# A change to a kernel

A Trainium2 kernel in Tile for eight cores. Each change is traced through the code before it is run; then its result is given, and at the end why.

## The inputs

From the reference program:

~~~python
D_MODEL = 2048
BATCH = 1
SEQ = 256
DEPTH = 1
D_FF = 5632
POOL_WINDOWS = (2, 4, 8, 16)
POOL_GROUPS = 4
POOL_GROUP_DIM = 256
POOL_WIDTH = POOL_GROUPS * POOL_GROUP_DIM
N_HEADS = 16
N_KV_GROUPS = 4
HEADS_PER_GROUP = N_HEADS // N_KV_GROUPS
HEAD_DIM = 128
Q_WIDTH = N_HEADS * HEAD_DIM
KV_WIDTH = N_KV_GROUPS * HEAD_DIM
CMP_BLOCK = 32
CMP_STRIDE = 16
CMP_HIDDEN = 256
SEL_BLOCK = 64
SEL_TOPK = 16
WINDOW = 512
NSA_Q_BLOCK = 64
N_NSA_BRANCHES = 3
FORCE_BONUS = 1000.0
IN_WIDTH = POOL_WIDTH + Q_WIDTH + 6 * KV_WIDTH + N_NSA_BRANCHES * N_HEADS + 2 * D_MODEL
RMS_EPS = 1e-6
kernel_name = 'hybrid_pool_nsa_macaron_block'
_drawn_inputs = setup_float32
def setup_float32(seed: int = 0) -> dict:
    key = jax.random.key(0)
    k = jax.random.split(key, 23)
    L = DEPTH
    f32 = jnp.float32
    def w(kk, shape, fan_in):
        return jax.random.normal(kk, shape, f32) * (fan_in ** -0.5)
    def gain(kk, shape):
        return 1.0 + 0.02 * jax.random.normal(kk, shape, f32)
    return {
        'x': jax.random.normal(k[0], (BATCH, SEQ, D_MODEL), f32),
        'ffn1_norm': gain(k[1], (L, D_MODEL)),
        'ffn1_w_gate': w(k[2], (L, D_MODEL, D_FF), D_MODEL),
        'ffn1_w_up': w(k[3], (L, D_MODEL, D_FF), D_MODEL),
        'ffn1_w_down': w(k[4], (L, D_FF, D_MODEL), D_FF),
        'mix_norm': gain(k[5], (L, D_MODEL)),
        'w_in': w(k[6], (L, D_MODEL, IN_WIDTH), D_MODEL),
        'pool_w': w(k[7], (L, POOL_GROUPS, POOL_GROUP_DIM, POOL_GROUP_DIM), POOL_GROUP_DIM),
        'pool_scale': gain(k[8], (L, POOL_WIDTH)),
        'cmp_pe_k': 0.1 * jax.random.normal(k[9], (L, CMP_BLOCK, HEAD_DIM), f32),
        'cmp_pe_v': 0.1 * jax.random.normal(k[10], (L, CMP_BLOCK, HEAD_DIM), f32),
        'cmp_k_w1': w(k[11], (L, CMP_BLOCK * HEAD_DIM, CMP_HIDDEN), CMP_BLOCK * HEAD_DIM),
        'cmp_k_w2': w(k[12], (L, CMP_HIDDEN, HEAD_DIM), CMP_HIDDEN),
        'cmp_v_w1': w(k[13], (L, CMP_BLOCK * HEAD_DIM, CMP_HIDDEN), CMP_BLOCK * HEAD_DIM),
        'cmp_v_w2': w(k[14], (L, CMP_HIDDEN, HEAD_DIM), CMP_HIDDEN),
        'w_pool_up': w(k[15], (L, POOL_WIDTH, D_MODEL), POOL_WIDTH),
        'w_nsa_up': w(k[16], (L, Q_WIDTH, D_MODEL), Q_WIDTH),
        'w_out': w(k[17], (L, D_MODEL, D_MODEL), D_MODEL),
        'ffn2_norm': gain(k[18], (L, D_MODEL)),
        'ffn2_w_gate': w(k[19], (L, D_MODEL, D_FF), D_MODEL),
        'ffn2_w_up': w(k[20], (L, D_MODEL, D_FF), D_MODEL),
        'ffn2_w_down': w(k[21], (L, D_FF, D_MODEL), D_FF),
        'final_norm': gain(k[22], (D_MODEL,)),
    }
def setup_float32(seed=0):
    import zlib
    import numpy as np
    out = dict(_drawn_inputs(seed))
    spreads = {}
    factors = {'ffn1_norm': 6.281,
     'mix_norm': 5.638,
     'pool_scale': 20.992,
     'cmp_pe_k': 111.962,
     'cmp_pe_v': 109.109,
     'ffn2_norm': 24.939,
     'final_norm': 22.712}
    for name, (base, spread) in spreads.items():
        noise = np.random.default_rng([zlib.crc32(name.encode()), seed]).standard_normal(out[name].shape)
        drawn = base * np.exp(spread * noise) if base else spread * noise
        out[name] = __import__('jax').numpy.asarray(drawn.astype(out[name].dtype))
    for name, factor in factors.items():
        out[name] = (out[name] * factor).astype(out[name].dtype)
    return out
def setup_inputs():
    return {k: jnp.asarray(v).astype(jnp.bfloat16) for k, v in setup_float32(0).items()}
~~~

## The kernel

This version passes the check below. Parts that the changes do not touch are left out, as marked.

~~~python
import ml_dtypes
import numpy as np
from concourse import bass, mybir
from concourse.replica_groups import get_cc_xor_peer_info, get_hbm_peer
BF = mybir.dt.bfloat16
F32 = mybir.dt.float32
ALU = mybir.AluOpType
AF = mybir.ActivationFunctionType
AX = mybir.AxisListType
ET = mybir.EngineType
D = 2048
KT = 16
FF = 704
NEG = -1e30
SCALE = 128 ** -0.5
EPS = 1e-6
WINS = (2, 4, 8, 16)
def input_shard_spec():
    r = ("core_a", "core_b", "hbm")
    return {
        "ffn1_w_gate": (None, None, r),
        "ffn1_w_up": (None, None, r),
# ... lines 23 to 58 left out
def kernel(tc, ins, outs):
    nc = tc.nc
    V, S, P, T = nc.vector, nc.scalar, nc.gpsimd, nc.tensor
# ... lines 62 to 69 left out
    with contextlib.ExitStack() as st:
        wp = st.enter_context(tc.sbuf_pool(name="wp", bufs=1))
        sp = st.enter_context(tc.sbuf_pool(name="sp", bufs=1))
        pp = st.enter_context(tc.psum_pool(name="pp", bufs=6))
        pq = st.enter_context(tc.psum_pool(name="pq", bufs=2))
        st.enter_context(tc.manual_schedule())
        def sb(shape, dt, name, tag=None):
            return sp.tile(shape, dt, name=name, tag=tag or name)
        def bank(name, dt=F32):
            return pp.tile([128, 512 if dt == F32 else 1024], dt, name=name, tag="ps")
        def small(name, dt=F32):
            return pq.tile([128, 512 if dt == F32 else 1024], dt, name=name, tag="sm")
        def mm(o, l, r, start, stop):
            return T.matmul(o, l, r, start=start, stop=stop, skip_group_check=True)
        H = (0, 1)
        bufA = [sb([128, 8, 384], BF, f"bufA_{h}") for h in H]
        bufB = [sb([128, 8, 258], BF, f"bufB_{h}") for h in H]
        kvr = [sb([128, 8, 128], BF, f"kvr_{h}") for h in H]
        ppr = [sb([128, 2, 32], F32, f"ppr_{h}") for h in H]
        def view(t, n):
            v = t[:].rearrange("p r f -> p (r f)")[:, :8 * n]
            return v.rearrange("p (r f) -> p r f", r=8)
        rs1 = [view(t, 256) for t in bufA]
        hr1 = [view(t, 258) for t in bufB]
        brc = [view(t, 384) for t in bufA]
        mrc = [view(t, 256) for t in bufB]
        hr2 = [view(t, 258) for t in bufA]
        rs2 = [view(t, 256) for t in bufB]
        frc = [view(t, 258) for t in bufA]
        shared = [t[:] for g in (bufA, bufB, kvr, ppr) for t in g]
        loads = []
        def after(i, j):
            tc.add_manual_dep(
                i.ins, j.ins.name,
                mybir.DependencyInfo(mybir.DependencyClass.Sync, mybir.DependencyReason.DATA),
                reason="load order",
            )
        gate = []
        def load(dst, src, window=3):
            i = nc.sync.dma_start(out=dst, in_=src)
            if gate:
                after(i, gate.pop())
            if len(loads) >= window:
                after(i, loads[-window])
            loads.append(i)
            return i
        const = sb([128, 417], BF, "const")
        xt = sb([128, 2, D], BF, "xt")
        g1r = sb([KT, 128], BF, "g1r")
        nc.scalar.dma_start(out=const[:], in_=const_d[:, :])
        nc.scalar.dma_start(out=g1r[:], in_=ins["ffn1_norm"][0].rearrange("(k p) -> k p", p=128))
        xv = ins["x"][0].rearrange("(h p) d -> p h d", p=128)
        def load_x(c):
            load(xt[:, :, 512 * c:512 * c + 512], xv[:, :, 512 * c:512 * c + 512])
        def load_gu(wg, wu, nm, tags, between=None):
            tiles = []
            for c in range(4):
                t = wp.tile([128, 4, 2 * FF], BF, name=f"{nm}_{c}", tag=tags[c])
                for a in range(2):
                    if between and (c, a) != (3, 1):
                        between(2 * c + a)
                    r = slice(512 * c + 256 * a, 512 * c + 256 * a + 256)
                    load(t[:, 2 * a:2 * a + 2, :FF], wg[0, r, :].rearrange("(k p) n -> p k n", p=128))
                    load(t[:, 2 * a:2 * a + 2, FF:], wu[0, r, :].rearrange("(k p) n -> p k n", p=128))
                tiles.append(t)
            return tiles
        def load_down(wd, nm, tags):
            tiles = []
            for c in range(3):
                t = wp.tile([128, 2, D], BF, name=f"{nm}_{c}", tag=tags[c])
                for a in range(2):
                    r = 256 * c + 128 * a
                    n = 128 if r < 640 else 64
                    load(t[:n, a, :1024], wd[0, r:r + n, :1024])
                    load(t[:n, a, 1024:], wd[0, r:r + n, 1024:])
                    tiles.append(t[:, a])
            return tiles
        gu1 = load_gu(ins["ffn1_w_gate"], ins["ffn1_w_up"], "gu1", ["ga", "gb", "gc", "gd"], lambda i: load_x({0: 0, 1: 1, 3: 2, 5: 3}[i]) if i in (0, 1, 3, 5) else None)
        xs = sb([128, 2, 256], BF, "xs")
        nc.sync.dma_start(out=xs[:], in_=xv[:, :, bass.ds(256 * pid, 256)])
# ... lines 150 to 163 left out
        w1 = wp.tile([128, KT, 512], BF, name="w1", tag="w1")
        wtm = wp.tile([128, KT, 304], BF, name="wtm", tag="wtm")
        w2 = [wp.tile([128, KT, 256], BF, name=f"w2_{i}", tag=("ga", "gb")[i]) for i in range(2)]
        win = ins["w_in"][0]
        def load_in(dst, c0, off, n, kk):
            if True:
                src = win[1024 * kk:1024 * kk + 1024, bass.ds(off, n)] if not isinstance(off, int) else \
                    win[1024 * kk:1024 * kk + 1024, off:off + n]
                load(dst[:, 8 * kk:8 * kk + 8, c0:c0 + n], src.rearrange("(k p) n -> p k n", p=128))
# ... lines 173 to 178 left out
        def loads_1():
            load_in(w1, 0, 1024 + 256 * pid, 256, 1)
            load_in(wtm, 0, off_b, 256, 0)
        cw1 = [wp.tile([128, KT, 256], BF, name=f"cw1_{i}", tag=("gc", "gd")[i]) for i in range(2)]
        cw2 = wp.tile([128, 2, 2, 128], BF, name="cw2", tag="cw2")
        pw = wp.tile([128, 2, 128], BF, name="pw", tag="pw")
        wpu = wp.tile([128, 8, 256], BF, name="wpu", tag="wd_2")
        wnu = wp.tile([128, KT, 256], BF, name="wnu", tag="wd_0")
        wo = wp.tile([128, KT, 256], BF, name="wo", tag="wd_1")
        def loads_2():
# ... lines 189 to 191 left out
            for i in range(2):
                for k in H:
                    load_in(w2[i], 0, 6192 + 2048 * i + 256 * pid, 256, k)
            for i, nm in enumerate(("k", "v")):
                for a in range(2):
                    load(cw1[i][:, 8 * a:8 * a + 8], ins[f"cmp_{nm}_w1"][0, 1024 * a:1024 * a + 1024].rearrange("(k p) n -> p k n", p=128))
# ... lines 198 to 209 left out
        one = const[:, 416:417]
        identf = sb([128, 128], F32, "identf")
        V.tensor_copy(out=identf[:], in_=ident)
        onesf = sb([128, 128], F32, "onesf")
        V.memset(onesf[:], 1.0)
        mhalf = sb([128, 1], F32, "mhalf")
        V.memset(mhalf[:], -0.5)
        def tofloat(src, n, name):
            t = sb([128, n], F32, name)
            V.tensor_copy(out=t[:], in_=src)
            return t
        hid1 = sb([128, 6, 256], BF, "hid1", tag="hid")
        P.memset(hid1[64:128, 5, :], 0.0)
        P.memset(wd1[5][64:128, :], 0.0)
        cc = st.enter_context(
            tc.collective(replica_groups=[list(range(8))], shared_outs=shared, sems=20)
        )
        sems = iter(cc.sems)
        def bcast(dst, src, **kw):
            s = next(sems)
            inc = cc.remote_dma_broadcast_einops(dst.bitcast(F32), src.bitcast(F32), remote_sem=s, **kw)
            cc.wait_inc(s, inc, acquire=[dst])
        mark = sb([128, 512], BF, "mark")
        def sent():
            return P.memset(mark[:], 0.0)
        def allgather(dst, src):
            bcast(dst, src, repeat="R p f -> S p R f")
        def alltoall(dst, src):
            bcast(dst, src, rearrange="R p S f -> S p R f")
        def pair(dst, src):
            s = next(sems)
            for arm in tc.SwitchCoreId([ET.Pool], n=128):
                peer = get_hbm_peer(arm.pa)
                d = dst[:, arm.logical % 2]
                cc.remote_dma_fused([
                    bass.RemoteDMATransfer(dma_engine_mask=m, srcs=[src], dsts=[bass.Dst(d, rid=rid, pnc=pnc, write_sem=s.sem)])
                    for m, rid, pnc in ((0x00FF, arm.pa.rid, arm.pa.pnc), (0xFF00, peer.peer_routing_id, peer.peer_pid))
                ])
            cc.wait_inc(s, 16, acquire=[dst[:]])
        def quad_exchange(dst, src):
            s = next(sems)
            for arm in tc.SwitchCoreId([ET.Pool], n=128):
                ln = arm.logical % 4
                todo = []
                for x in range(4):
# ... lines 255 to 272 left out
            cc.wait_inc(s, 16, acquire=[dst[:]])
        def rms_cols(ssq, name):
            a = sb([128, 1], F32, name + "_a")
            V.tensor_scalar(out=a[:], in0=ssq, scalar1=1.0 / D, scalar2=EPS, op0=ALU.mult, op1=ALU.add)
            b = sb([128, 1], F32, name + "_b")
            P.tensor_tensor(out=b[:], in0=a[:], in1=mhalf[:], op=ALU.pow)
            return b
        def rms_bcast(rstd, dst, name):
            dg = sb([128, 128], F32, name + "_dg")
            V.tensor_scalar(out=dg[:], in0=identf[:], scalar1=rstd[:, 0:1], scalar2=None, op0=ALU.mult)
            ps = small(name + "_ps")
            T.matmul(ps[:, :128], onesf[:], dg[:], start=True, stop=True)
            V.tensor_copy(out=dst, in_=ps[:, :128])
        def bc(ap, n, w):
            return ap.unsqueeze(1).to_broadcast([128, n, w])
        def joint(tiles, nm):
            t = wp.tile([128, KT, 128], BF, name=nm, tag="joint")
            def part(k0, n, eng):
                eng(
                    out=t[:, k0:k0 + n, :].rearrange("p k (a c) -> p k a c", a=2),
                    in_=tiles[k0 // 4][:, k0 % 4:k0 % 4 + n].rearrange("p k (a c) -> p k a c", a=2)[:, :, :, 640:704],
                )
            return t, part
        def wcol(tiles, k, i):
            kind, j = i
            if kind == "x":
                return j[:, k, :]
            t = tiles[k // 4][:, k % 4, :]
            if kind == "g":
                return t[:, 128 * j:128 * j + 128]
            return t[:, FF + 128 * j:FF + 128 * j + 128]
        xT = sb([128, KT, 256], BF, "xT", tag="xT")
        jt1, jpart1 = joint(gu1, "jt1")
        ssx = sb([128, 2, 4], F32, "ssx")
        junk = sb([128, 512], BF, "junk")
        gps = small("g1p", BF)
        T.transpose(gps[:, :KT], g1r[:, :], ident[:KT, :KT])
        g1f = sb([128, KT], F32, "g1f")
        V.tensor_copy(out=g1f[:], in_=gps[:, :KT])
        def xchunk(c):
            ps = small(f"xtp{c}", BF)
            for j in range(4):
                k = 4 * c + j
                for h in H:
                    T.transpose(ps[:, 256 * j + 128 * h:256 * j + 128 * h + 128], xt[:, h, 128 * k:128 * k + 128], ident)
            for j in range(4):
                k = 4 * c + j
                if j % 2 == 0:
                    V.tensor_scalar(out=xT[:, k, :], in0=ps[:, 256 * j:256 * j + 256], scalar1=g1f[:, k:k + 1], scalar2=None, op0=ALU.mult)
                else:
                    S.activation(out=xT[:, k, :], in_=ps[:, 256 * j:256 * j + 256], func=AF.Copy, scale=g1f[:, k:k + 1])
            for h in H:
                S.activation(out=junk[:], in_=xt[:, h, 512 * c:512 * c + 512], func=AF.Square, accum_out=ssx[:, h, c:c + 1])
        order1 = [5, 0, 1, 2, 3, 4]
        banks = {i: bank(f"f1_{i}") for i in order1}
        def f1mm(i, k):
            b = banks[i]
            if i < 5:
                mm(b[:, :256], wcol(gu1, k, ("g", i)), xT[:, k, :], k == 0, k == KT - 1)
                mm(b[:, 256:], wcol(gu1, k, ("u", i)), xT[:, k, :], False, k == KT - 1)
            else:
                mm(b[:, :256], wcol(gu1, k, ("x", jt1)), xT[:, k, :], k == 0, k == KT - 1)
        def f1evict(i):
            gs = sb([128, 2, 256], BF, f"gs1_{i}", tag=f"gs1_{i % 2}")
            si = sb([128, 256], BF, f"si1_{i}", tag=f"si1_{i % 2}")
            if i < 5:
                V.tensor_tensor(out=gs[:], in0=banks[i][:].rearrange("p (a b) -> p a b", a=2), in1=bc(rbc1[:], 2, 256), op=ALU.mult)
                S.activation(out=si[:], in_=gs[:, 0, :], func=AF.Silu)
                V.tensor_tensor(out=hid1[:, i, :], in0=gs[:, 1, :], in1=si[:], op=ALU.mult)
            else:
                V.tensor_tensor(out=gs[:64, 0, :], in0=banks[i][:64, :256], in1=rbc1[:64], op=ALU.mult)
                V.tensor_tensor(out=gs[:64, 1, :], in0=banks[i][64:128, :256], in1=rbc1[64:128], op=ALU.mult)
                S.activation(out=si[:64], in_=gs[:64, 0, :], func=AF.Silu)
                V.tensor_tensor(out=hid1[:64, i, :], in0=gs[:64, 1, :], in1=si[:64], op=ALU.mult)
        xchunk(0)
        for c in range(3):
            for a in range(2):
                jpart1(4 * c + 2 * a, 2, V.tensor_copy)
                for k in range(4 * c + 2 * a, 4 * c + 2 * a + 2):
                    for i in order1[1:] + order1[:1]:
                        f1mm(i, k)
                if a == 0:
                    xchunk(c + 1)
        ssq = sb([128, 2], F32, "ssq")
        V.tensor_reduce(out=ssq[:], in_=ssx[:], axis=AX.X, op=ALU.add)
        rbc1 = sb([128, 256], F32, "rbc1")
        for h in H:
            rms_bcast(rms_cols(ssq[:, h:h + 1], f"rx{h}"), rbc1[:, 128 * h:128 * h + 128], f"rx{h}")
        for a in range(2):
            jpart1(12 + 2 * a, 2, V.tensor_copy)
        for i in order1:
            for k in range(12, KT):
                f1mm(i, k)
            f1evict(i)
        gmf = tofloat(gm[:], 2, "gmf")
        g2f = tofloat(g2[:], 2, "g2f")
        pscf = tofloat(psc[:], 1, "pscf")
        yp1 = sb([128, 2, KT, 128], BF, "yp1", tag="xT")
        def d1mm(ps, j, m, k, h, first, last):
            mm(ps[:, 128 * j:128 * j + 128], wd1[k][:, 128 * m:128 * m + 128], hid1[:, k, 128 * h:128 * h + 128], first, last)
        def d1evict(h, b, ps, eng):
            eng(out=yp1[:, h, 4 * b:4 * b + 4, :].rearrange("p a b -> p (a b)"), in_=ps[:])
        def down1(h):
            todo = range(4)
            if h == 0:
                ps2 = [bank(f"d1_0{b}") for b in range(2)]
                for ks in (order1[:4], order1[4:]):
                    for b in range(2):
                        for j in range(4):
                            for k in ks:
                                d1mm(ps2[b], j, 4 * b + j, k, 0, j == 0 and k == order1[0], k == order1[5])
                        if ks[-1] == order1[5]:
                            d1evict(0, b, ps2[b], S.copy if b % 2 == 0 else V.tensor_copy)
                todo = range(2, 4)
            for b in todo:
                ps = bank(f"d1_{h}{b}")
                for j in range(4):
                    for k in order1:
                        d1mm(ps, j, 4 * b + j, k, h, k == order1[0], k == order1[5])
                d1evict(h, b, ps, V.tensor_copy if h == 0 and b % 2 == 1 else S.copy)
        def send1(h):
            alltoall(rs1[h], yp1[:, h].rearrange("p (s m) f -> p s (m f)", s=8))
        def sum8(src, name):
            a = sb([128, 4, 256], BF, name + "_a", tag="sum_a")
            V.tensor_tensor(out=a[:], in0=src[:, 0:4, :], in1=src[:, 4:8, :], op=ALU.add)
            b = sb([128, 2, 256], F32, name + "_b", tag="sum_b")
            V.tensor_tensor(out=b[:], in0=a[:, 0:2, :], in1=a[:, 2:4, :], op=ALU.add)
            c = sb([128, 256], F32, name + "_c", tag="sum_c")
            V.tensor_tensor(out=c[:], in0=b[:, 0, :], in1=b[:, 1, :], op=ALU.add)
            return c
        def share_a(hT, gf, name):
            pay = sb([128, 258], BF, name + "_pay")
            sq = sb([128, 2, 128], BF, name + "_sq")
            S.activation(out=sq[:], in_=hT[:], func=AF.Square)
            for m in range(2):
                V.tensor_scalar(out=pay[:, 128 * m:128 * m + 128], in0=hT[:, m, :], scalar1=gf[:, m:m + 1], scalar2=None, op0=ALU.mult)
            return pay, sq
        def share_b(ps_, dst, name):
            pay, sq = ps_
            ps = small(name + "_ss")
            for m in range(2):
                mm(ps[:, 0:1], sq[:, m, :], one, m == 0, m == 1)
            V.tensor_copy(out=pay[:, 256:258].bitcast(F32), in_=ps[:, 0:1])
            allgather(dst, pay[:])
        h1T = [sb([128, 2, 128], F32, f"h1T_{h}") for h in H]
        h2T = [sb([128, 2, 128], F32, f"h2T_{h}") for h in H]
        def resid1(h):
            c = sum8(rs1[h], f"s1_{h}")
            V.scalar_tensor_tensor(out=h1T[h][:], in0=c[:].rearrange("p (a b) -> p a b", a=2), scalar=0.5, in1=xrT[:, :, 128 * h:128 * h + 128], op0=ALU.mult, op1=ALU.add)
            return share_a(h1T[h], gmf, f"sh1_{h}")
        halfi = sb([128, 128], BF, "halfi")
        P.tensor_scalar(out=halfi[:], in0=ident, scalar1=0.5, scalar2=None, op0=ALU.mult)
        def resid1_pe(h):
            ps = small(f"s1_{h}")
            o = ps[:, :256]
            for r in range(8):
                mm(o, halfi[:], rs1[h][:, r, :], r == 0, False)
            mm(o.rearrange("p (a b) -> p a b", a=2), ident, xrT[:, :, 128 * h:128 * h + 128], False, True)
            v = o.rearrange("p (a b) -> p a b", a=2)
            r = share_a(v, gmf, f"sh1_{h}")
            S.copy(out=h1T[h][:], in_=v)
            return r
        def norm_a(src, name):
            q = sb([128, 1], F32, name + "_q")
            V.tensor_reduce(out=q[:], in_=src.bitcast(F32)[:, :, 128:129].rearrange("p r o -> p o r"), axis=AX.X, op=ALU.add)
            rt = rms_cols(q[:], name)
            dg = sb([128, 128], F32, name + "_dg")
            V.tensor_scalar(out=dg[:], in0=identf[:], scalar1=rt[:, 0:1], scalar2=None, op0=ALU.mult)
            return rt, dg
        def norm_b(ra, name):
            rt, dg = ra
            rb = sb([128, 128], F32, name + "_bc")
            ps = small(name + "_ps")
            T.matmul(ps[:, :128], onesf[:], dg[:], start=True, stop=True)
            V.tensor_copy(out=rb[:], in_=ps[:, :128])
            return rt, rb
        def kslice(t, k):
            return t[:, k // 2, 128 * (k % 2):128 * (k % 2) + 128]
# ... lines 451 to 459 left out
        V.tensor_copy(out=xrT[:].rearrange("p a b -> p (a b)"), in_=psx[:, :512])
# ... lines 461 to 471 left out
        def pj1(h):
            ps = bank(f"pj1_{h}")
            for m in (2, 3, 0, 1):
                for k in range(KT):
                    mm(ps[:, 128 * m:128 * m + 128], w1[:, k, 128 * m:128 * m + 128], kslice(hr1[h], k), k == 0, k == KT - 1)
            return ps
        def pj1_out(h, ps):
            rt, rb = nrm1[h]
            p3 = ps[:].rearrange("p (a b) -> p a b", a=4)
            V.tensor_tensor(out=kvs[h][:, 0:256].rearrange("p (a b) -> p a b", a=2), in0=p3[:, 2:4], in1=bc(rb[:], 2, 128), op=ALU.mult)
            V.tensor_tensor(out=qT[h][:], in0=p3[:, 0:2], in1=bc(rb[:], 2, 128), op=ALU.mult)
        def pjt(h):
            rt, rb = nrm1[h]
            ps2 = bank(f"pjt_{h}")
            for k in range(KT):
                mm(ps2[:, :304], kslice(hr1[h], k), wtm[:, k, :], k == 0, k == KT - 1)
            S.activation(out=kvs[h][:, 256:512], in_=ps2[:, 0:256], func=AF.Copy, scale=rt[:, 0:1])
            quad_exchange(kvr[h], kvs[h][:])
            rh = sb([128, 1], F32, f"rth_{h}")
            V.tensor_scalar(out=rh[:], in0=rt[:], scalar1=0.5, scalar2=None, op0=ALU.mult)
            gt = sb([128, 48], F32, f"gt_{h}")
            S.activation(out=gt[:], in_=ps2[:, 256:304], func=AF.Tanh, scale=rh[:, 0:1])
            V.tensor_scalar(out=gsel[h][:], in0=gt[:].rearrange("p (b n) -> p b n", b=3)[:, :, bass.ds(2 * vpid, 2)], scalar1=0.5, scalar2=0.5, op0=ALU.mult, op1=ALU.add)
        pj2bank = {}
        def pj2(h, a):
            rt, rb = nrm1[h]
            if a == 0:
                pj2bank[h] = bank(f"pj2_{h}")
            ps = pj2bank[h]
            for m in (2 * a, 2 * a + 1):
                for k in range(KT):
                    mm(ps[:, 128 * m:128 * m + 128], w2[m // 2][:, k, 128 * (m % 2):128 * (m % 2) + 128], kslice(hr1[h], k), k == 0, k == KT - 1)
            gl = sb([128, 2, 128], F32, f"gl_{h}{a}", tag=f"gl{a}")
            V.tensor_tensor(out=gl[:], in0=ps[:, 256 * a:256 * a + 256].rearrange("p (a b) -> p a b", a=2), in1=bc(rb[:], 2, 128), op=ALU.mult)
            S.activation(out=tg[h][:, 256 * a:256 * a + 256], in_=gl[:].rearrange("p a b -> p (a b)"), func=AF.Tanh, scale=0.5)
        HX = sb([128, 4, 16], F32, "HX")
        HB = sb([128, 4, 16], BF, "HB")
        bpay = [sb([128, 384], BF, f"bpay_{h}") for h in H]
        def cmp1(h):
            cx = sb([128, 2, 8, 16], BF, f"cx_{h}")
            for i in range(2):
                V.tensor_tensor(out=cx[:, i], in0=kvr[h][:, i].rearrange("p (c q) -> p c q", c=8), in1=bc(peT[:, i, :], 8, 16), op=ALU.add)
            ps = small(f"cp_{h}")
            for i in range(2):
                for m in range(2):
                    o = ps[:, 16 * i + 8 * m:16 * i + 8 * m + 8]
                    for p in range(16):
                        mm(o, cw1[i][:, p, 128 * m:128 * m + 128], cx[:, i, :, p], p == 0, p == 15)
            pps = sb([128, 32], F32, f"pps_{h}")
            V.tensor_copy(out=pps[:], in_=ps[:, :32])
            pair(ppr[h], pps[:])
        def poolmix(h):
            ps = small(f"pm_{h}")
            for j in range(2):
                o = ps[:, 128 * j:128 * j + 128]
                if h == 0:
                    mm(o, kvr[0][:, 6 + j], pmat[:, 0:128], True, True)
                else:
                    mm(o, kvr[0][:, 6 + j], pmat[:, 128:256], True, False)
                    mm(o, kvr[1][:, 6 + j], pmat[:, 256:384], False, True)
            pl = sb([128, 2, 128], BF, f"pl_{h}")
            S.copy(out=pl[:].rearrange("p a b -> p (a b)"), in_=ps[:, :256])
            ps2 = small(f"pa_{h}")
            for j in range(2):
                mm(ps2[:, :128], pw[:, j, :], pl[:, j, :], j == 0, j == 1)
            S.activation(out=bpay[h][:, 256:384], in_=ps2[:, :128], func=AF.Copy, scale=pscf[:, 0:1])
        def cmp2(h):
            n = 7 if h == 0 else 15
            a = [ppr[h][:, s].rearrange("p (g c) -> p g c", g=4) for s in range(2)]
            if h == 0:
                V.tensor_tensor(out=HX[:, :, 0:7], in0=a[0][:, :, 0:7], in1=a[1][:, :, 1:8], op=ALU.add)
                lo = 0
            else:
                pa = ppr[0][:, 0].rearrange("p (g c) -> p g c", g=4)
                V.tensor_tensor(out=HX[:, :, 7:8], in0=pa[:, :, 7:8], in1=a[1][:, :, 0:1], op=ALU.add)
                V.tensor_tensor(out=HX[:, :, 8:15], in0=a[0][:, :, 0:7], in1=a[1][:, :, 1:8], op=ALU.add)
                lo = 7
            th = sb([128, 4, 16], F32, f"th_{h}")
            S.activation(out=th[:, :, lo:n], in_=HX[:, :, lo:n], func=AF.Tanh, scale=0.5)
            V.scalar_tensor_tensor(out=HB[:, :, lo:n], in0=th[:, :, lo:n], scalar=1.0, in1=HX[:, :, lo:n], op0=ALU.add, op1=ALU.mult)
            ps = small(f"c2_{h}")
            for m in range(2):
                mm(ps[:, 0:n], cw2[:, 0, m, :], HB[:, m, 0:n], m == 0, m == 1)
            for m in range(2):
                mm(ps[:n, 128:256], HB[:, 2 + m, 0:n], cw2[:, 1, m, :], m == 0, m == 1)
            kc = sb([128, 16], BF, f"kc_{h}")
            vc = sb([16, 128], BF, f"vc_{h}")
            S.activation(out=kc[:, 0:n], in_=ps[:, 0:n], func=AF.Copy, scale=0.5)
            S.activation(out=vc[:n, :], in_=ps[:n, 128:256], func=AF.Copy, scale=0.5)
            return n, kc, vc
        att = [{}, {}]
        def attn_s(h):
            a = att[h]
            w = 128 * (h + 1)
            mx = a["mx"] = sb([128, 4], F32, f"mx_{h}")
            if h == 0:
                sbk = bank("sc0")
                s4 = sbk[:].rearrange("p (a b) -> p a b", a=4)
                for b in range(2):
                    for e in range(2):
                        mm(s4[:, 2 * b + e], qT[0][:, e, :], kvr[0][:, 2 + b], b + e == 0, False)
                mm(s4, ident, bc(maska, 4, 128), False, True)
                V.tensor_reduce(out=mx[:], in_=s4, axis=AX.X, op=ALU.max)
                sview = [s4[:, j] for j in range(4)]
            else:
                sview = []
                for b in range(2):
                    sbk = bank(f"sc1{b}")
                    s2 = sbk[:].rearrange("p (a b) -> p a b", a=2)
                    for e in range(2):
                        for kb in range(2):
                            mm(s2[:, e, 128 * kb:128 * kb + 128], qT[1][:, e, :], kvr[kb][:, 2 + b], e + kb == 0, False)
                    mm(s2, ident, bc(maskb, 2, 256), False, True)
                    V.tensor_reduce(out=mx[:, 2 * b:2 * b + 2], in_=s2, axis=AX.X, op=ALU.max)
                    sview += [s2[:, 0], s2[:, 1]]
            a["sview"] = sview
        def exps(h, views, mx, pr, nm):
            n = len(views)
            nb = sb([128, n], F32, f"nb{nm}_{h}")
            V.tensor_scalar(out=nb[:], in0=mx[:], scalar1=-1e29, scalar2=-SCALE, op0=ALU.max, op1=ALU.mult)
            sm = sb([128, n], F32, f"sm{nm}_{h}")
            for j in range(n):
                S.activation(out=pr[j], in_=views[j], func=AF.Exp, bias=nb[:, j:j + 1], scale=SCALE, accum_out=sm[:, j:j + 1])
            return sm
        def coef(h, sm, g, nm, n):
            cf = sb([128, n], F32, f"cf{nm}_{h}")
            V.tensor_scalar(out=cf[:], in0=sm[:], scalar1=1e-30, scalar2=None, op0=ALU.max)
            V.reciprocal(out=cf[:], in_=cf[:])
            V.tensor_tensor(out=cf[:], in0=cf[:], in1=g, op=ALU.mult)
            dg = sb([128, n, 128], BF, f"dg{nm}_{h}", tag=f"dg{nm}")
            for j in range(n):
                V.tensor_scalar(out=dg[:, j, :], in0=ident, scalar1=cf[:, j:j + 1], scalar2=None, op0=ALU.mult)
            return dg
        def attn_e(h):
            a = att[h]
            w = 128 * (h + 1)
            pr = a["pr"] = sb([128, 4, w], BF, f"pr_{h}", tag="pr")
            sm = exps(h, a["sview"], a["mx"], [pr[:, j, :] for j in range(4)], "s")
            a["dg"] = coef(h, sm, gsel[h][:, 1:3].rearrange("p a b -> p (a b)"), "s", 4)
        def attn_c(h):
            a = att[h]
            n, kc, a["vc"] = cmp2(h)
            cb = small(f"scc_{h}")
            c2 = cb[:, :2 * n].rearrange("p (a b) -> p a b", a=2)
            for e in range(2):
                mm(c2[:, e], qT[h][:, e, :], kc[:, 0:n], e == 0, False)
            mm(c2, ident, bc(maskc[h][:, 0:n], 2, n), False, True)
            mx = sb([128, 2], F32, f"mxc_{h}")
            V.tensor_reduce(out=mx[:], in_=c2, axis=AX.X, op=ALU.max)
            pc = a["pc"] = sb([128, 2, 16], BF, f"pc_{h}")
            sm = exps(h, [c2[:, e] for e in range(2)], mx, [pc[:, e, 0:n] for e in range(2)], "c")
            a["dgc"] = coef(h, sm, gsel[h][:, 0], "c", 2)
            a["n"] = n
        def attn_p(h):
            a = att[h]
            nk = h + 1
            pr, dg = a["pr"], a["dg"]
            pt = a["pt"] = sb([128, 4 * nk, 128], BF, f"pt_{h}", tag="pt")
            for b in range(nk):
                ps = bank(f"pt_{h}{b}")
                for j in range(4):
                    mm(ps[:, 128 * j:128 * j + 128], pr[:, j, 128 * b:128 * b + 128], dg[:, j, :], j == 0, True)
                dst = pt[:, 4 * b:4 * b + 4, :].rearrange("p a b -> p (a b)")
                if b == 0:
                    V.tensor_copy(out=dst, in_=ps[:])
                else:
                    S.copy(out=dst, in_=ps[:])
        def attn_pc(h):
            a = att[h]
            n = a["n"]
            ps = small(f"ptc_{h}")
            for e in range(2):
                mm(ps[:n, 128 * e:128 * e + 128], a["pc"][:, e, 0:n], a["dgc"][:, e, :], e == 0, True)
            pct = a["pct"] = sb([16, 256], BF, f"pct_{h}")
            S.copy(out=pct[:n, :], in_=ps[:n, :256])
        def attn_o(h):
            a = att[h]
            nk, n = h + 1, a["n"]
            po = bank(f"po_{h}")
            for e in range(2):
                o = po[:, 128 * e:128 * e + 128]
                first = True
                for b in range(2):
                    for kb in range(nk):
                        mm(o, kvr[kb][:, 4 + b], a["pt"][:, 4 * kb + 2 * b + e, :], first, False)
                        first = False
                mm(o, a["vc"][:n, :], a["pct"][:n, 128 * e:128 * e + 128], False, True)
            V.tensor_copy(out=bpay[h][:, 0:256], in_=po[:, :256])
            allgather(brc[h], bpay[h][:])
        def up(h):
            ps = bank(f"up_{h}")
            for j in range(2):
                for r in range(8):
                    mm(ps[:, 128 * j:128 * j + 128], wpu[:, r, 128 * j:128 * j + 128], brc[h][:, r, 256:384], r == 0, r == 7)
            for j in range(2):
                for k in range(KT):
                    mm(ps[:, 256 + 128 * j:384 + 128 * j], wnu[:, k, 128 * j:128 * j + 128], kslice(brc[h], k), k == 0, k == KT - 1)
            t = sb([128, 512], F32, f"mg_{h}", tag="mg")
            V.scalar_tensor_tensor(out=t[:], in0=tg[h][:], scalar=1.0, in1=ps[:], op0=ALU.add, op1=ALU.mult)
            mp = sb([128, 256], BF, f"mp_{h}")
            V.tensor_tensor(out=mp[:], in0=t[:, 0:256], in1=t[:, 256:512], op=ALU.add)
            allgather(mrc[h], mp[:])
        h2tok = [sb([128, 256], F32, f"h2tok_{h}") for h in H]
        def wout(h):
            ps = bank(f"wo_{h}")
            for j in range(2):
                for k in range(KT):
                    mm(ps[:, 128 * j:128 * j + 128], wo[:, k, 128 * j:128 * j + 128], kslice(mrc[h], k), k == 0, k == KT - 1)
            V.scalar_tensor_tensor(out=h2T[h][:], in0=ps[:, :256].rearrange("p (a b) -> p a b", a=2), scalar=0.5, in1=h1T[h][:], op0=ALU.mult, op1=ALU.add)
            return share_a(h2T[h], g2f, f"sh2_{h}")
        def wout_tok(h):
            pt = small(f"h2t_{h}")
            for j in range(2):
                T.transpose(pt[:, 128 * j:128 * j + 128], h2T[h][:, j, :], identf[:])
            S.copy(out=h2tok[h][:], in_=pt[:, :256])
        hid2t = sb([128, 2, 6, 128], BF, "hid2", tag="hid")
        hid2 = [hid2t[:, h] for h in H]
        jt2, jpart2 = joint(gu2, "jt2")
        nrm2 = [None, None]
        def ffn2_mm(h, b):
            ps = bank(f"f2_{h}{b}")
            if b < 2:
                tl = [("g", 2 * b), ("g", 2 * b + 1), ("u", 2 * b), ("u", 2 * b + 1)]
            else:
                tl = [("x", jt2), ("g", 4), ("u", 4)]
            for m, i in enumerate(tl):
                for k in range(KT):
                    mm(ps[:, 128 * m:128 * m + 128], wcol(gu2, k, i), kslice(hr2[h], k), k == 0, k == KT - 1)
            return ps
        def ffn2_out(h, b, ps):
            rt, rb = nrm2[h]
            if True:
                gs = sb([128, 4, 128], BF, f"gs2_{h}{b}", tag=f"gs1_{b}")
                si = sb([128, 2, 128], BF, f"si2_{h}{b}", tag=f"si2_{b}")
                p3 = ps[:].rearrange("p (a b) -> p a b", a=4)
                if b < 2:
                    V.tensor_tensor(out=gs[:], in0=p3, in1=bc(rb[:], 4, 128), op=ALU.mult)
                    S.activation(out=si[:], in_=gs[:, 0:2, :], func=AF.Silu)
                    V.tensor_tensor(out=hid2[h][:, 2 * b:2 * b + 2, :], in0=gs[:, 2:4, :], in1=si[:], op=ALU.mult)
                else:
                    V.tensor_tensor(out=gs[:, 0:2], in0=p3[:, 1:3], in1=bc(rb[:], 2, 128), op=ALU.mult)
                    S.activation(out=si[:, 0, :], in_=gs[:, 0, :], func=AF.Silu)
                    V.tensor_tensor(out=hid2[h][:, 4, :], in0=gs[:, 1, :], in1=si[:, 0, :], op=ALU.mult)
                    V.tensor_tensor(out=gs[:64, 2, :], in0=p3[:64, 0, :], in1=rb[:64], op=ALU.mult)
                    V.tensor_tensor(out=gs[:64, 3, :], in0=p3[64:128, 0, :], in1=rb[64:128], op=ALU.mult)
                    S.activation(out=si[:64, 1, :], in_=gs[:64, 2, :], func=AF.Silu)
                    V.tensor_tensor(out=hid2[h][:64, 5, :], in0=gs[:64, 3, :], in1=si[:64, 1, :], op=ALU.mult)
        yp2 = sb([128, 2, D], BF, "yp2", tag="xT")
        order2 = [5, 4, 0, 1, 2, 3]
        rs2p = [bufB[1][:].rearrange("p r f -> p (r f)")[:, 1024 * p:1024 * p + 1024].rearrange("p (r f) -> p r f", r=8) for p in H]
        def down2(h):
            y = yp2[:, h]
            pss = [bank(f"d2_{h}{b}") for b in range(4)]
            def cols(k, b):
                w = wd2[k]
                if h == 0:
                    return w[:, 512 * b:512 * b + 512]
                return w.rearrange("p (s a f) -> p s a f", s=8, a=2)[:, 4 * (b % 2):4 * (b % 2) + 4, b // 2, :]
            def go(b, ks):
                o = pss[b][:] if h == 0 else pss[b][:].rearrange("p (s f) -> p s f", s=4)
                for k in ks:
                    mm(o, hid2[h][:, k, :], cols(k, b), k == order2[0], k == order2[5])
            def ev(b):
                (S.copy if b % 2 == 0 else V.tensor_copy)(out=y[:, 512 * b:512 * b + 512], in_=pss[b][:])
            for b in range(2):
                go(b, order2[:4])
            for b in range(2):
                go(b, order2[4:])
                ev(b)
            if h == 1:
                alltoall(rs2p[0], y[:, :1024].rearrange("p (s f) -> p s f", s=8))
            for b in range(2, 4):
                go(b, order2)
                ev(b)
            if h == 1:
                alltoall(rs2p[1], y[:, 1024:].rearrange("p (s f) -> p s f", s=8))
            else:
                alltoall(rs2[h], y.rearrange("p (s f) -> p s f", s=8))
        def final_tail():
            ps = small("s2_1")
            for p in H:
                for r in range(8):
                    mm(ps[:, 128 * p:128 * p + 128], halfi[:], rs2p[p][:, r, :], r == 0, r == 7)
            h3 = sb([128, 256], F32, "h3_1", tag="h1T_1")
            V.tensor_tensor(out=h3[:], in0=ps[:, :256], in1=h2tok[1][:], op=ALU.add)
            final_send(1, h3)
        obt = sb([128, 2, 8, 256], BF, "obt", tag="xt")
        def final(h):
            c = sum8(rs2[h], f"s2_{h}")
            h3 = sb([128, 256], F32, f"h3_{h}", tag=f"h1T_{h}")
            V.scalar_tensor_tensor(out=h3[:], in0=c[:], scalar=0.5, in1=h2tok[h][:], op0=ALU.mult, op1=ALU.add)
            final_send(h, h3)
        def final_send(h, h3):
            pay = sb([128, 258], BF, f"fp_{h}")
            jk = sb([128, 256], BF, f"fj_{h}")
            S.activation(out=jk[:], in_=h3[:], func=AF.Square, accum_out=pay[:, 256:258].bitcast(F32))
            V.tensor_tensor(out=pay[:, 0:256], in0=h3[:], in1=gfin[:], op=ALU.mult)
            allgather(frc[h], pay[:])
        def final_out(h):
            q = sb([128, 1], F32, f"fq_{h}")
            V.tensor_reduce(out=q[:], in_=frc[h].bitcast(F32)[:, :, 128:129].rearrange("p r o -> p o r"), axis=AX.X, op=ALU.add)
            rt = rms_cols(q[:], f"fr_{h}")
            ob = obt[:, h]
            V.tensor_scalar(out=ob[:, 0:5], in0=frc[h][:, 0:5, 0:256], scalar1=rt[:, 0:1], scalar2=None, op0=ALU.mult)
            S.activation(out=ob[:, 5:8], in_=frc[h][:, 5:8, 0:256], func=AF.Copy, scale=rt[:, 0:1])
            rows = out[0, 128 * h:128 * h + 128, :].rearrange("p (a b) -> p a b", a=8)
            nc.sync.dma_start(out=rows[:, 0:5], in_=ob[:, 0:5])
            (nc.scalar if h else nc.sync).dma_start(out=rows[:, 5:8], in_=ob[:, 5:8])
        def nrm1a(h):
            nrm1[h] = norm_a(hr1[h], f"n1_{h}")
        def nrm1b(h):
            nrm1[h] = norm_b(nrm1[h], f"n1_{h}")
        nrm1a(0)
        p1 = pj1(0)
        nrm1b(0)
        pj1_out(0, p1)
        pay1 = resid1(1)
        share_b(pay1, hr1[1], "sh1_1")
        pjt(0)
        peT = sb([128, 2, 16], F32, "peT")
        pps_ = small("pep", BF)
        for i in range(2):
            T.transpose(pps_[:, 16 * i:16 * i + 16], pek[:, i, :], ident[:16, :16])
        V.tensor_copy(out=peT[:].rearrange("p a b -> p (a b)"), in_=pps_[:, :32])
        pj2(0, 0)
        pj2(0, 1)
        cmp1(0)
        attn_s(0)
        poolmix(0)
        attn_e(0)
        nrm1a(1)
        p1 = pj1(1)
        nrm1b(1)
        pj1_out(1, p1)
        attn_c(0)
        attn_p(0)
        pjt(1)
        attn_pc(0)
        attn_o(0)
        pj2(1, 0)
        cmp1(1)
        up(0)
        pj2(1, 1)
        attn_s(1)
        attn_e(1)
        poolmix(1)
        attn_c(1)
        attn_p(1)
        attn_pc(1)
        attn_o(1)
        w0 = wout(0)
        share_b(w0, hr2[0], "sh2_0")
        wout_tok(0)
        up(1)
        P.memset(hid2t[64:128, :, 5, :], 0.0)
        P.memset(wd2[5][64:128, :], 0.0)
        for k in range(0, KT, 4):
            jpart2(k, 4, V.tensor_copy)
        nrm2[0] = norm_a(hr2[0], "n2_0")
        f = ffn2_mm(0, 2)
        nrm2[0] = norm_b(nrm2[0], "n2_0")
        ffn2_out(0, 2, f)
        w1_ = wout(1)
        f = ffn2_mm(0, 0)
        share_b(w1_, hr2[1], "sh2_1")
        wout_tok(1)
        ffn2_out(0, 0, f)
        f = ffn2_mm(0, 1)
        ffn2_out(0, 1, f)
        down2(0)
        nrm2[1] = norm_a(hr2[1], "n2_1")
        f = ffn2_mm(1, 2)
        nrm2[1] = norm_b(nrm2[1], "n2_1")
        ffn2_out(1, 2, f)
        f = ffn2_mm(1, 0)
        ffn2_out(1, 0, f)
        final(0)
        f = ffn2_mm(1, 1)
        ffn2_out(1, 1, f)
        final_out(0)
        down2(1)
        final_tail()
        final_out(1)
~~~

## The check

Each version is built for the chip and then run in the instruction-level simulator with its race detector on. The run must end, and the outputs must be finite and agree with the reference within bounds. A version can fail by a data race, a semaphore race, a deadlock, NaN or inf, wrong values, a read of memory that it has not written, or a refusal by the build. The simulator fills memory that was never written with NaN and refuses most reads of bytes that still belong to an earlier tile. Tile gives a tile its slot at its first write; tiles of one tag take their slots in the order in which the code first writes them, while other ready work may be reordered; a deadlock over slots is found when the kernel is built. The race detector takes semaphore waits and drains, with what follows from them, as order. Queue order serves between TensorE's matmuls and transposes, except in the row-tile case below; on another engine it does not order a compute instruction's write after an earlier compute instruction's read, whatever the distance. It also counts as data races, when nothing orders them, two engines on one PSUM bank and 32-partition quadrant, reads included; two matmuls from different row tiles of one tiling mode into one bank and quadrant; and two Pool instructions in which different Q7 cores both read or both write the same 16 partitions, the cores being counted from each operand's start partition. A wait on an engine's compute instruction covers its earlier compute instructions. Most reads of SBUF or PSUM bytes last written under another tensor's name are refused, padding included.

## Change 1, to the kernel above

~~~diff
--- before.py
+++ after.py
@@ -229,7 +229,7 @@
             s = next(sems)
             inc = cc.remote_dma_broadcast_einops(dst.bitcast(F32), src.bitcast(F32), remote_sem=s, **kw)
             cc.wait_inc(s, inc, acquire=[dst])
-        mark = sb([128, 512], BF, "mark")
+        mark = sb([128, 128], BF, "mark")
         def sent():
             return P.memset(mark[:], 0.0)
         def allgather(dst, src):
@@ -305,6 +305,9 @@
         jt1, jpart1 = joint(gu1, "jt1")
         ssx = sb([128, 2, 4], F32, "ssx")
         junk = sb([128, 512], BF, "junk")
+        warm = sb([128, 1], F32, "warm")
+        V.memset(warm[:], 0.0)
+        S.activation(out=warm[:], in_=warm[:], func=AF.Silu)
         gps = small("g1p", BF)
         T.transpose(gps[:, :KT], g1r[:, :], ident[:KT, :KT])
         g1f = sb([128, KT], F32, "g1f")
@@ -323,7 +326,7 @@
                     S.activation(out=xT[:, k, :], in_=ps[:, 256 * j:256 * j + 256], func=AF.Copy, scale=g1f[:, k:k + 1])
             for h in H:
                 S.activation(out=junk[:], in_=xt[:, h, 512 * c:512 * c + 512], func=AF.Square, accum_out=ssx[:, h, c:c + 1])
-        order1 = [5, 0, 1, 2, 3, 4]
+        order1 = [0, 1, 2, 3, 4, 5]
         banks = {i: bank(f"f1_{i}") for i in order1}
         def f1mm(i, k):
             b = banks[i]
@@ -347,23 +350,28 @@
         xchunk(0)
         for c in range(3):
             for a in range(2):
-                jpart1(4 * c + 2 * a, 2, V.tensor_copy)
+                jpart1(4 * c + 2 * a, 2, P.tensor_copy)
                 for k in range(4 * c + 2 * a, 4 * c + 2 * a + 2):
-                    for i in order1[1:] + order1[:1]:
+                    for i in order1:
                         f1mm(i, k)
                 if a == 0:
                     xchunk(c + 1)
         ssq = sb([128, 2], F32, "ssq")
         V.tensor_reduce(out=ssq[:], in_=ssx[:], axis=AX.X, op=ALU.add)
         rbc1 = sb([128, 256], F32, "rbc1")
-        for h in H:
-            rms_bcast(rms_cols(ssq[:, h:h + 1], f"rx{h}"), rbc1[:, 128 * h:128 * h + 128], f"rx{h}")
+        rxa = [rms_cols(ssq[:, h:h + 1], f"rx{h}") for h in H]
         for a in range(2):
-            jpart1(12 + 2 * a, 2, V.tensor_copy)
-        for i in order1:
+            jpart1(12 + 2 * a, 2, P.tensor_copy)
+        order1 = [0, 5, 1, 2, 3, 4]
+        for n, i in enumerate(order1):
             for k in range(12, KT):
                 f1mm(i, k)
-            f1evict(i)
+            if n == 1:
+                for h in H:
+                    rms_bcast(rxa[h], rbc1[:, 128 * h:128 * h + 128], f"rx{h}")
+                f1evict(order1[0])
+            if n:
+                f1evict(i)
         gmf = tofloat(gm[:], 2, "gmf")
         g2f = tofloat(g2[:], 2, "g2f")
         pscf = tofloat(psc[:], 1, "pscf")
@@ -536,6 +544,8 @@
                 mm(ps2[:, :128], pw[:, j, :], pl[:, j, :], j == 0, j == 1)
             S.activation(out=bpay[h][:, 256:384], in_=ps2[:, :128], func=AF.Copy, scale=pscf[:, 0:1])
         def cmp2(h):
+            att[h]["c2n"] = cmp2a(h)
+        def cmp2a(h):
             n = 7 if h == 0 else 15
             a = [ppr[h][:, s].rearrange("p (g c) -> p g c", g=4) for s in range(2)]
             if h == 0:
@@ -549,6 +559,8 @@
             th = sb([128, 4, 16], F32, f"th_{h}")
             S.activation(out=th[:, :, lo:n], in_=HX[:, :, lo:n], func=AF.Tanh, scale=0.5)
             V.scalar_tensor_tensor(out=HB[:, :, lo:n], in0=th[:, :, lo:n], scalar=1.0, in1=HX[:, :, lo:n], op0=ALU.add, op1=ALU.mult)
+            return n
+        def cmp2b(h, n):
             ps = small(f"c2_{h}")
             for m in range(2):
                 mm(ps[:, 0:n], cw2[:, 0, m, :], HB[:, m, 0:n], m == 0, m == 1)
@@ -610,7 +622,7 @@
             a["dg"] = coef(h, sm, gsel[h][:, 1:3].rearrange("p a b -> p (a b)"), "s", 4)
         def attn_c(h):
             a = att[h]
-            n, kc, a["vc"] = cmp2(h)
+            n, kc, a["vc"] = cmp2b(h, a["c2n"])
             cb = small(f"scc_{h}")
             c2 = cb[:, :2 * n].rearrange("p (a b) -> p a b", a=2)
             for e in range(2):
@@ -717,7 +729,7 @@
                     S.activation(out=si[:64, 1, :], in_=gs[:64, 2, :], func=AF.Silu)
                     V.tensor_tensor(out=hid2[h][:64, 5, :], in0=gs[:64, 3, :], in1=si[:64, 1, :], op=ALU.mult)
         yp2 = sb([128, 2, D], BF, "yp2", tag="xT")
-        order2 = [5, 4, 0, 1, 2, 3]
+        order2 = [0, 1, 2, 3, 4, 5]
         rs2p = [bufB[1][:].rearrange("p r f -> p (r f)")[:, 1024 * p:1024 * p + 1024].rearrange("p (r f) -> p r f", r=8) for p in H]
         def down2(h):
             y = yp2[:, h]
@@ -733,14 +745,15 @@
                     mm(o, hid2[h][:, k, :], cols(k, b), k == order2[0], k == order2[5])
             def ev(b):
                 (S.copy if b % 2 == 0 else V.tensor_copy)(out=y[:, 512 * b:512 * b + 512], in_=pss[b][:])
-            for b in range(2):
+            early = 3 if h == 0 else 2
+            for b in range(early):
                 go(b, order2[:4])
-            for b in range(2):
+            for b in range(early):
                 go(b, order2[4:])
                 ev(b)
             if h == 1:
                 alltoall(rs2p[0], y[:, :1024].rearrange("p (s f) -> p s f", s=8))
-            for b in range(2, 4):
+            for b in range(early, 4):
                 go(b, order2)
                 ev(b)
             if h == 1:
@@ -784,9 +797,9 @@
         nrm1a(0)
         p1 = pj1(0)
         nrm1b(0)
-        pj1_out(0, p1)
         pay1 = resid1(1)
         share_b(pay1, hr1[1], "sh1_1")
+        pj1_out(0, p1)
         pjt(0)
         peT = sb([128, 2, 16], F32, "peT")
         pps_ = small("pep", BF)
@@ -796,11 +809,12 @@
         pj2(0, 0)
         pj2(0, 1)
         cmp1(0)
+        poolmix(0)
         attn_s(0)
-        poolmix(0)
+        nrm1a(1)
         attn_e(0)
-        nrm1a(1)
         p1 = pj1(1)
+        cmp2(0)
         nrm1b(1)
         pj1_out(1, p1)
         attn_c(0)
@@ -809,46 +823,47 @@
         attn_pc(0)
         attn_o(0)
         pj2(1, 0)
+        attn_s(1)
         cmp1(1)
+        poolmix(1)
+        attn_e(1)
         up(0)
-        pj2(1, 1)
-        attn_s(1)
-        attn_e(1)
-        poolmix(1)
+        cmp2(1)
         attn_c(1)
         attn_p(1)
         attn_pc(1)
         attn_o(1)
+        pj2(1, 1)
         w0 = wout(0)
         share_b(w0, hr2[0], "sh2_0")
         wout_tok(0)
         up(1)
         P.memset(hid2t[64:128, :, 5, :], 0.0)
         P.memset(wd2[5][64:128, :], 0.0)
+        nrm2[0] = norm_a(hr2[0], "n2_0")
         for k in range(0, KT, 4):
             jpart2(k, 4, V.tensor_copy)
-        nrm2[0] = norm_a(hr2[0], "n2_0")
-        f = ffn2_mm(0, 2)
+        f = ffn2_mm(0, 0)
         nrm2[0] = norm_b(nrm2[0], "n2_0")
-        ffn2_out(0, 2, f)
+        ffn2_out(0, 0, f)
         w1_ = wout(1)
-        f = ffn2_mm(0, 0)
+        f = ffn2_mm(0, 1)
         share_b(w1_, hr2[1], "sh2_1")
         wout_tok(1)
-        ffn2_out(0, 0, f)
-        f = ffn2_mm(0, 1)
         ffn2_out(0, 1, f)
+        f = ffn2_mm(0, 2)
+        ffn2_out(0, 2, f)
         down2(0)
         nrm2[1] = norm_a(hr2[1], "n2_1")
-        f = ffn2_mm(1, 2)
+        f = ffn2_mm(1, 0)
         nrm2[1] = norm_b(nrm2[1], "n2_1")
-        ffn2_out(1, 2, f)
-        f = ffn2_mm(1, 0)
         ffn2_out(1, 0, f)
-        final(0)
         f = ffn2_mm(1, 1)
         ffn2_out(1, 1, f)
+        final(0)
+        f = ffn2_mm(1, 2)
+        ffn2_out(1, 2, f)
+        down2(1)
         final_out(0)
-        down2(1)
         final_tail()
         final_out(1)
~~~

### Trace

1. Hunks in order.
- `mark` shrinks from 512 to 128 columns.
- A `warm` tile is added, with a V memset and an S Silu.
- `order1` becomes `[0,1,2,3,4,5]`, then `[0,5,1,2,3,4]` for the tail.
- `jpart1` moves from V to P.
- `rms_bcast` and `f1evict(0)` are delayed until after bank 5's matmuls.
- `cmp2` splits into `cmp2a` and `cmp2b`, passing through `att[h]["c2n"]`.
- `order2` becomes ascending, and `down2(0)` opens three banks early.
- `pj1_out(0)` goes behind `share_b(pay1, ...)`.
- `poolmix(0)`, `nrm1a(1)`, `cmp2(0)`, `attn_s(1)`, `poolmix(1)`, `attn_e(1)` and `cmp2(1)` move.
- `pj2(1, 1)` moves behind `attn_o(1)`.
- `norm_a` for n2_0 goes ahead of `jpart2`.
- FFN2 groups run 0, 1, 2, and `final(0)` and `final_out(0)` move later.

2. `mark` is only written in the printed lines, by `P.memset(mark[:], 0.0)`, which covers all 128 columns. `warm` is written by V, then read and rewritten by S on the same tile name; silu(0) is 0. Both are harmless.

3. Does the new `order1` break an accumulation group? `f1mm` sets start at k == 0 for each bank. For i < 5 the gate half clears the bank and the up half, with start False, overwrites clear bits. The tail runs k = 12..15 only, with stop at 15. Bank 0 gets 12..15, then bank 5, then `rbc1` is written, then `f1evict(0)` and `f1evict(5)`, then bank 1. `rbc1` is therefore written before every eviction that reads it. The closures `d1mm` and `down1` see the final list: `ks` is [0,5,1,2], then [3,4]. Start falls at j == 0, k == 0, and stop and eviction at order1[5] = 4. `order1[4:]` ends in 4, so `ks[-1] == order1[5]` holds on the second pass. The group is sound.

4. Can P do `jpart1`? It is an SBUF-to-SBUF bf16 copy starting at partition 0, with four dimensions, [128, 2, 2, 64]. GpSimd is barred from PSUM, not SBUF. Successive parts write disjoint k slices (0..1, 2..3, up to 14..15). The memsets on partitions 64:128 ahead of it are of `hid1` and `wd1[5]`, other bytes, but they start at partition 64, so different Q7 cores write the same 16 partitions and the pair needs an order. Legal, if that pair is ordered.

5. Do the delayed `rms_bcast` calls starve the two "sm" slots? xtp3 is read by V and S ahead of them; rx0_ps and rx1_ps are each copied out by V at once. The six "ps" slots are held by f1 banks, but rms uses "sm". No cycle appears.

6. The split `cmp2`: `cmp2(0)` runs before `attn_c(0)`, so `c2n` = 7 exists, and HB columns 0..6 are written. `cmp2(1)` writes 7..14 after `attn_c(0)` and before `attn_c(1)`, which reads 0..14 for n = 15. `att` is bound before any call. Every byte read is written.

7. Bank holding: pj2_1 is first written in `pj2(1, 0)` and its last reader now follows `attn_o(1)`. First writes on tag "ps" are then pj2_1, sc10, sc11, up_0, pt_10, pt_11, po_1. Would po_1, the seventh, need pj2_1's slot? Slots come from a free pool, and sc10 and sc11 are finished by `attn_e(1)`, ahead of po_1. A free slot exists without pj2_1. Strict rotation would deadlock here, but nothing printed states rotation.

8. Single-slot tags: pr_1 and dgs_1 are written by `attn_e(1)`, after `attn_p(0)` read the old ones. pt_1 comes after `attn_o(0)`. `tg[1]` columns 256..511 are written in `pj2(1, 1)`, still before `up(1)` reads them. These close.

9. Shared buffers across cores: `hr1 = [view(t, 258) for t in bufB]` and `mrc = [view(t, 256) for t in bufB]` occupy the same bytes. `mrc[1]` is written on all eight cores by every core's `allgather(mrc[h], mp[:])` in `up(1)`. Readers of `hr1[1]` are `norm_a`, `pj1(1)`, `pjt(1)`, `pj2(1, 0)` and `pj2(1, 1)`. What tells a sending core X that a core Y has finished those reads?

10. X's send needs `ps` of `up(1)`, which reads `brc[1]`. So X has waited on `brc[1]` arriving from Y, sent by Y's `attn_o(1)`. Before the change Y's TensorE order was `pj2(1, 1)`, then attention and `attn_o(1)`. Matmuls complete in program order, as the Trainium skill says of TensorE, so Y's brc[1] implied that its hr1[1] reads were finished.

11. After the change Y runs `attn_o(1)` and then `pj2(1, 1)`. Y's chain to the send is po_1, `V.tensor_copy` into `bpay[1]`, then the DMA of `allgather(brc[1], ...)`. None of it waits for `pj2(1, 1)`. First trip of that call: m = 2, k = 0 reads `kslice(hr1[1], 0)`, row 0 columns 0..127. Middle: m = 2, k = 15 reads row 7 columns 128..255. Last: m = 3, k = 15. All 32 matmuls read the buffer after the payload may have left.

12. Does another message carry the order? X runs its own `pj2(1, 1)`, which orders only X's reads. X's `wout(0)` waits for mrc[0] from Y, sent in Y's `up(0)`, which precedes Y's `attn_o(1)`. X's `share_b(w0, hr2[0], ...)` sends hr2[0], but X first reads hr2[0] in `norm_a(hr2[0])`, after `up(1)`. The pair and quad messages are earlier still. No receipt in X before the mrc[1] send follows Y's `pj2(1, 1)`.

13. Could `cc.wait_inc(s, inc, acquire=[dst])` close it? It waits for increments at the receiver of new data; the printed helper shows no signal from Y back to X that Y's `dst` is free. Its internals are not printed.

14. Do the other reuses keep a chain? brc over rs1 is covered by hr1, mrc[0] over hr1[0] by brc[0], hr2 over brc by mrc, rs2 over mrc by hr2, and frc over hr2 by rs2. All remain ordered, since `pj2(0, ...)` precedes `attn_o(0)` and all FFN2 groups of a half precede its `down2`. Only mrc[1] over hr1[1] lost its chain.

15. `down2(0)` with `early` = 3: banks 0, 1, 2 take k = 0..3, then 4..5, and bank 3 takes all six. Start is k = 0 and stop k = 5 for each bank. `ffn2_out(0, 2, f)` writes hid2 columns 4 and 5 beforehand. `jpart2` precedes every use of jt2. Sound. The tail `down2(1)`, `final_out(0)`, `final_tail()` changes no buffer reuse.

16. Partly or wholly unseen lines (quad_exchange, loads_2, lines 461 to 471) do not lie between `attn_o(1)` and `up(1)`.

17. Weighing: steps 9 to 12 give a remote write of bufB[1] that nothing printed orders after another core's TensorE reads. Timing would probably hide it, since X runs `wout(0)` first, so values might still agree; the race detector goes by order, not by time. The rotation deadlock of step 7 is less likely. The forecast is a data race on bufB[1], the rest of doubt resting on a possible ready handshake inside the collective helper.

Verdict before the run: it fails with a data race (chance of passing: 14 in 100).

### Result

The version failed with a data race.

~~~text
concourse.bass_interp.WorkerRaceCondition: Worker process crashed during simulation: 1 (exit code 1), 2 (exit code 1), 3 (exit code 1), 4 (exit code 1), 5 (exit code 1), 6 (exit code 1), 7 (exit code 1), 8 (exit code 1)
Worker 1 raised bass_rust.RaceCondition: Multi-core race on bufB_1_115: prior op issued by core 0, current op issued by core 1 (detected on core 0)
WRITE(bufB_1_115) without proper synchronization with prior op READ(bufB_1_115) which is core 0 PE instruction #1888, but this WRITE is only synchronized with core 0 PE instructions through #1850.
Prior Instruction I-2112 :  PE Matmult out=[dt.float32@pj2_1_1695_set+384:[[512, 128], [1, 128]]] in=[dt.bfloat16@bufB_1_115_set+258:[[2064, 128], [1, 128]], dt.bfloat16@w2_1_182_set+640:[[4096, 128], [1, 128]]] start_tensor_calc=False stop_tensor_calc=False tile_size=(128, 128) tile_position=(0, 0) ldweights=False  layer=timed_kernel
Current Instruction I-2231 :  PL RemoteDMABroadcastHostgenTriggerAnt wait:S[DVE_88]>=126 out=[dt.float32@bufB_1_115_set:[[1032, 128], [1, 1024]]] in=[dt.float32@mp_1_2229_set:[[128, 128], [1, 128]]] contiguous_bytes=512 remote_sem=113 remote_sem_name=collective_12_88 local_sem_update=SyncUpdate(sync_type='semaphore', id=134, ant_name='DMAHOSTGEN1_88', update_mode='sem-add-imm', update_value=16, update_reg=None) src_stride_d=0 src_stride_i=262144 src_stride_j=0 dst_stride_s=512 dst_stride_i=262144 dst_stride_j=0 dim_i=128 dim_j=1 dst_shared=False cce=0 cce_dtype=0 replica_group_size=8 port_peer [cut]
Prior Instruction Traceback:
File "kernel.py", line 836, in kernel
pj2(1, 1)
File "kernel.py", line 511, in pj2
mm(ps[:, 128 * m:128 * m + 128], w2[m // 2][:, k, 128 * (m % 2):128 * (m % 2) + 128], kslice(hr1[h], k), k == 0, k == KT - 1)
File "kernel.py", line 83, in mm
return T.matmul(o, l, r, start=start, stop=stop, skip_group_check=True)
~~~

## Trying a fix

Steps 9 to 12 found it: core 1's `mrc[1]` broadcast I-2231 overwrites `bufB_1`, while core 0's I-2112, PE #1888, in `pj2(1, 1)` reads it, ordered only through #1850. That call must precede the matmuls of `attn_o(1)`, whose payload releases the peers. The message is cut after `port_peer`.

~~~diff
--- before.py
+++ after.py
@@ -833,6 +833,6 @@
         attn_p(1)
         attn_pc(1)
+        pj2(1, 1)
         attn_o(1)
-        pj2(1, 1)
         w0 = wout(0)
         share_b(w0, hr2[0], "sh2_0")
~~~

Every TensorE read of `hr1[1]` now precedes the `po_1` matmuls, hence the `bpay[1]` copy, the `brc[1]` receipt and each peer's `mrc[1]` send. `pj2_1` is released before the seventh bank `po_1`, so even rotating slots would do. The later buffer reuses in `bufA` and `bufB` keep their chains. What remains is a fault after I-2231 that this race hid, chiefly around the reordered FFN2 and left-out lines. Chance of passing: 90 in 100.

The patched version passed the check.

The pass confirms that the named race is gone and that nothing it hid fails the check; it was not run on a chip. The patch cures the fault, giving up the change's placing of `pj2(1, 1)` behind `attn_o(1)`, so those matmuls no longer follow the `brc[1]` payload. "That call must precede" is too strong: a buffer of its own for `mrc[1]` would also remove the overlap.

## Why change 1 failed

`cc.wait_inc` executes nothing here and tells a sender nothing about readers; this comes from the tools' settled facts. Before the change, `pj2(1, 1)` preceded `attn_o(1)` on TensorE, so the receipt of `brc[1]` covered its reads too.

On a chip only the checker objects, as far as the printed lines show: core 0's 32 matmuls follow `attn_o(1)` directly, while the write needs a broadcast and core 1's `up(1)`. No wait guarantees that margin, and it was not run.

The trace in hindsight. The forecast was right, by the right cause. Steps 9 to 12 decided it, and they hold.

Step 1 errs on `final(0)`: it follows the second of the three FFN2 groups in both versions, and only `final_out(0)` moves later, behind `down2(1)`. Step 3 errs on `d1mm`, which gets its flags from `down1` and reads no list itself.

Step 7's rotation doubt is settled for the failing version: it was built and simulated, so no slot deadlock was found. The patched version keeps the order of first writes and only brings the last reader of pj2_1 ahead of po_1. Step 13's "It waits for increments" is false of the call itself: `cc.wait_inc` here only declares a count, and this core's later accesses of the acquired buffer wait for it. The step's point, that no signal goes back from Y to X, stands. Step 16 set left-out lines aside, and none bears on the pair named.

To carry over. When a reader of a remotely written buffer is moved past a send, find the next remote write into the same bytes under any view, and check that, from every core, some message that its sender has waited for still leaves after that core's reader.
